# A change to a kernel

A Trainium2 kernel in raw Bass. Each change is traced through the code before it is run; then its result is given, and at the end why.

## The inputs

From the reference program:

~~~python
D_MODEL = 1024
BATCH = 1
SEQ = 1024
DEPTH = 1
RET_HEADS = 4
RET_QK_DIM = D_MODEL // RET_HEADS
RET_V_DIM = 2 * RET_QK_DIM
RET_QK_WIDTH = RET_HEADS * RET_QK_DIM
RET_V_WIDTH = RET_HEADS * RET_V_DIM
RET_CHUNK = 128
ROPE_BASE = 10000.0
LRU_WIDTH = D_MODEL
LRU_BLOCK = 256
LRU_BLOCKS = LRU_WIDTH // LRU_BLOCK
LRU_CONV = 4
LRU_C = 8.0
FFN_HIDDEN = ((8 * D_MODEL // 3 + 255) // 256) * 256
FFN_CONV = 3
NORM_EPS = 1e-6
GN_EPS = 1e-5
IN_SIZES = (RET_QK_WIDTH, RET_QK_WIDTH, RET_V_WIDTH, RET_V_WIDTH, LRU_WIDTH, LRU_WIDTH, D_MODEL, D_MODEL)
IN_WIDTH = sum(IN_SIZES)
SPLIT_POINTS = [int(v) for v in np.cumsum(IN_SIZES)[:-1]]
kernel_name = "hybrid_retention_rglru_convffn"
_drawn_inputs = setup_inputs
def setup_inputs(seed: int = 0) -> dict:
    key = jax.random.key(seed)
    ks = jax.random.split(key, 24)
    f = jnp.float32
    def nrm(k, shape, scale):
        return jax.random.normal(k, shape, f) * scale
    u = jax.random.uniform(ks[12], (DEPTH, LRU_WIDTH), f, 0.9, 0.999)
    a0 = u ** (1.0 / LRU_C)
    return {
        "x": nrm(ks[0], (BATCH, SEQ, D_MODEL), 1.0),
        "in_norm_g": 1.0 + nrm(ks[1], (DEPTH, D_MODEL), 0.02),
        "w_in": nrm(ks[2], (DEPTH, D_MODEL, IN_WIDTH), D_MODEL ** -0.5),
        "ret_gn_g": 1.0 + nrm(ks[3], (DEPTH, RET_V_WIDTH), 0.02),
        "w_ret_o": nrm(ks[4], (DEPTH, RET_V_WIDTH, D_MODEL), RET_V_WIDTH ** -0.5),
        "lru_conv_w": nrm(ks[5], (DEPTH, LRU_CONV, LRU_WIDTH), LRU_CONV ** -0.5),
        "lru_conv_b": nrm(ks[6], (DEPTH, LRU_WIDTH), 0.02),
        "lru_w_a": nrm(ks[7], (DEPTH, LRU_BLOCKS, LRU_BLOCK, LRU_BLOCK), LRU_BLOCK ** -0.5),
        "lru_b_a": nrm(ks[8], (DEPTH, LRU_BLOCKS, LRU_BLOCK), 0.02),
        "lru_w_i": nrm(ks[9], (DEPTH, LRU_BLOCKS, LRU_BLOCK, LRU_BLOCK), LRU_BLOCK ** -0.5),
        "lru_b_i": nrm(ks[10], (DEPTH, LRU_BLOCKS, LRU_BLOCK), 0.02),
        "lru_a_param": jnp.log(a0) - jnp.log1p(-a0),
        "w_rnn_o": nrm(ks[13], (DEPTH, LRU_WIDTH, D_MODEL), LRU_WIDTH ** -0.5),
        "w_out": nrm(ks[14], (DEPTH, D_MODEL, D_MODEL), D_MODEL ** -0.5),
        "ffn_norm_g": 1.0 + nrm(ks[15], (DEPTH, D_MODEL), 0.02),
        "w_up": nrm(ks[16], (DEPTH, D_MODEL, 2 * FFN_HIDDEN), D_MODEL ** -0.5),
        "ffn_conv_w": nrm(ks[17], (DEPTH, FFN_CONV, 2 * FFN_HIDDEN), FFN_CONV ** -0.5),
        "ffn_conv_b": nrm(ks[18], (DEPTH, 2 * FFN_HIDDEN), 0.02),
        "w_down": nrm(ks[19], (DEPTH, FFN_HIDDEN, D_MODEL), FFN_HIDDEN ** -0.5),
        "final_norm_g": 1.0 + nrm(ks[20], (D_MODEL,), 0.02),
    }
def setup_inputs(seed=0):
    import zlib
    import numpy as np
    out = dict(_drawn_inputs(seed))
    spreads = {}
    factors = {'in_norm_g': 3.117,
     'ret_gn_g': 8.0,
     'lru_b_a': 54.286,
     'lru_b_i': 40.632,
     'ffn_norm_g': 11.371,
     'ffn_conv_b': 11.302,
     'final_norm_g': 8.7,
     'lru_conv_b': 3.65}
    for name, (base, spread) in spreads.items():
        noise = np.random.default_rng([zlib.crc32(name.encode()), seed]).standard_normal(out[name].shape)
        drawn = base * np.exp(spread * noise) if base else spread * noise
        out[name] = __import__('jax').numpy.asarray(drawn.astype(out[name].dtype))
    for name, factor in factors.items():
        out[name] = (out[name] * factor).astype(out[name].dtype)
    return out
~~~

## The kernel

This version passes the check below. Parts that the changes do not touch are left out, as marked.

~~~python
import concourse.bass as bass
from concourse import mybir
F32 = mybir.dt.float32
F32R = mybir.dt.float32r
ALU = mybir.AluOpType
ACT = mybir.ActivationFunctionType
P = 128
D = 1024
S = 1024
KT = D // P
HALF = 512
HEADS = 4
CHUNK = 128
NCH = S // CHUNK
QK = 256
VD = 512
BC = 256
BE = KT * BC
IN_W = 10240
FFN = 2816
GROUPS = FFN // BC
LRU_BLOCKS = 4
NORM_EPS = 1e-6
GN_EPS = 1e-5
HI, LO = 0, 1
XR_PAIRS, GR_PAIRS, V_PAIRS, QK_PAIRS, G_PAIRS, M_PAIRS = (0, 2), (2, 4), (4, 8), (8, 12), (12, 16), (16, 20)
PAIR_RNNO = IN_W // BC // 2
PAIR_RETO = PAIR_RNNO + 2
PAIR_OUT = PAIR_RETO + HEADS
PAIR_FFN = PAIR_OUT + 2
COL = {XR_PAIRS: 6144, GR_PAIRS: 6144, V_PAIRS: 0, QK_PAIRS: -4096, G_PAIRS: -2048, M_PAIRS: 0}
PRM = {}
# ... lines 33 to 37 left out
PRM_W = _at
CON = {"vscale": 0, "gam": 4, "gam2": 8, "chunk": 12}
CON_W = 16
def build(nc, a):
    ds = bass.ds
    top = [nc.sbuf_base + (-nc.sbuf_base) % 64]
    def at(name, shape, dt, offset):
        n = 4
        for x in shape[1:]:
            n *= x
        assert offset + n <= nc.sbuf_top, (name, offset + n - nc.sbuf_top)
        return nc.alloc_sbuf_tensor_at(name, shape, dt, offset=offset), offset + n
    def fixed(name, shape, dt=F32):
        t, top[0] = at(name, shape, dt, top[0])
        return t
    raw = fixed("raw", [P, 2, BE])
# ... lines 54 to 62 left out
    A = top[0] + (-top[0]) % 64
    B = A + 64 * 1024
    C = B + 64 * 1024
# ... lines 66 to 107 left out
    ps = nc.alloc_psum_tensor("ps", [P, 8, HALF], F32)
    scr = nc.dram_tensor("scr", [IN_W, S], F32, kind="Internal").ap()
    scr_v = nc.dram_tensor("scr_v", [S, HEADS * VD], F32, kind="Internal").ap()
    scr_y = nc.dram_tensor("scr_y", [D, S], F32, kind="Internal").ap()
    scr_r = nc.dram_tensor("scr_r", [D, S], F32, kind="Internal").ap()
    ROW_Q, ROW_K, ROW_G, ROW_XC, ROW_GR, ROW_MR, ROW_MN = 0, 1024, 4096, 6144, 7168, 8192, 9216
# ... lines 114 to 123 left out
    sem = {n: nc.alloc_semaphore(n) for n in names}
    raw_in, w_hi, w_split, blk = ([sem[n + "0"], sem[n + "1"]] for n in ("raw", "whi", "wsp", "blk"))
    ost_ready, stored = [sem["ost0"], sem["ost1"]], [sem["sto0"], sem["sto1"]]
    def load_block(sp_, pair, slot, first, second):
        sp_.wait_ge(w_split[slot], pair + 1)
        for dst, src in (first, second):
            sp_.dma_start(dst, src).then_inc(raw_in[slot], 16)
    def load_columns(sp_, pair, slot, w, col):
        r = raw[:, slot, :].rearrange("p (k c) -> p k c", k=KT)
        v = w.rearrange("(k p) n -> p k n", p=P)
        load_block(sp_, pair, slot, *((r[:, 4 * q:4 * q + 4, :], v[:, 4 * q:4 * q + 4, ds(col, BC)]) for q in range(2)))
    def load_rows(sp_, pair, slot, w, row):
        r = raw[:, slot, :].rearrange("p (k c) -> p k c", k=2)
        load_block(sp_, pair, slot, *((r[:, k, :], w[ds(row + k * P, P), :]) for k in range(2)))
    def split_hi(act, pair, slot, n=BE):
        act.wait_ge(raw_in[slot], pair * 32 + 32)
        act.wait_ge(blk[slot], pair + 1)
        act.activation(ws[:, slot, HI, 0:n], raw[:, slot, 0:n], ACT.Copy).then_inc(w_hi[slot], 1)
    def split_lo(dve, pair, slot, n=BE):
        dve.wait_ge(w_hi[slot], pair + 1)
        dve.tensor_tensor(ws[:, slot, LO, 0:n], raw[:, slot, 0:n], ws[:, slot, HI, 0:n].bitcast(F32),
                          ALU.subtract).then_inc(w_split[slot], 1)
    def alone(eng):
        eng.sem_inc(sem["alone"], 1)
    def block_ready(pe, pair, slot):
        pe.wait_ge(w_split[slot], pair + 2)
    def split_after(f, eng, pair, slot):
        f(eng, pair, 1) if slot == 0 else f(eng, pair + 1, 0)
    def mm3(pe, out, w, x, first, last):
        pe.matmul(out, w(HI), x(HI), start=first, stop=False, skip_group_check=True)
        pe.matmul(out, w(HI), x(LO), start=False, stop=False, skip_group_check=True)
        return pe.matmul(out, w(LO), x(HI), start=False, stop=last, skip_group_check=True)
    def feature_jobs(pe, slot, src, bank0, before, done):
        w = ws[:, slot, :, :].rearrange("p a (k c) -> p a k c", k=KT)
        for job in range(4):
            half, m = job // 2, job % 2
            before(job)
            for k in range(KT):
                last = mm3(pe, ps[:, bank0 + job, :], lambda q: w[:, q, k, m * P:(m + 1) * P],
                           lambda q: src[:, q, k, half * HALF:(half + 1) * HALF], k == 0, k == KT - 1)
            last.then_inc(done if job < 3 else blk[slot], 1)
    def token_jobs(pe, slot, src, bank0, before, done):
        w = ws[:, slot, :, :].rearrange("p a (k c) -> p a k c", k=KT)
        for job in range(4):
            before(job)
            for t in (2 * job, 2 * job + 1):
                for k in range(KT):
                    last = mm3(pe, ps[:, bank0 + job, (t % 2) * BC:(t % 2 + 1) * BC],
                               lambda q: src[:, q, k, t * P:(t + 1) * P], lambda q: w[:, q, k, :],
                               k == 0, k == KT - 1)
            last.then_inc(done if job < 3 else blk[slot], 1)
    def norm_scale_act(act, src, waits, ss_sem, std_sem, out, half):
        for t in range(4 * half, 4 * half + 4):
            waits(t)
            act.activation(out(t), src[:, t, :], ACT.Square, accum_out=rms_ss[:, t:t + 1]).then_inc(ss_sem, 1)
        act.wait_ge(ss_sem, 4 * half + 4)
        cols = slice(4 * half, 4 * half + 4)
        act.activation(rms_rs[:, cols], rms_ss[:, cols], ACT.Sqrt, scale=1.0 / D,
                       bias=eps_norm[:, 0:1]).then_inc(std_sem, 1)
    def norm_apply_dve(dve, src, dst, std_sem, rs_sem, xn_sem, half):
        cols = slice(4 * half, 4 * half + 4)
        dve.wait_ge(std_sem, half + 1)
        dve.reciprocal(rms_rs[:, cols], rms_rs[:, cols]).then_inc(rs_sem, 1)
        dve.wait_ge(rs_sem, half + 1)
        for t in range(4 * half, 4 * half + 4):
            dve.tensor_scalar(dst[:, t, :], src[:, t, :], rms_rs[:, t:t + 1], None, ALU.mult).then_inc(xn_sem, 1)
    def turn_bank(n):
        return n if n < 8 else 4 + n % 4
# ... lines 192 to 202 left out
    def first_block(pe, slot_jobs, src_turn, sems):
        def before(job):
            if job == 0:
                pe.wait_ge(sems[2], 8)
            if job == 2:
                turn_pe(pe, range(8, 16), src_turn, *sems)
                pe.wait_ge(sems[2], 16)
        slot_jobs(before)
    def turn_hi(act, n, dst, g, ps_sem, hi_sem):
        half, k = n // 8, n % 8
        act.wait_ge(ps_sem, n + 1)
        act.activation(dst[:, HI, k, half * HALF:(half + 1) * HALF], ps[:, turn_bank(n), :], ACT.Copy,
                       scale=prm[:, g + k:g + k + 1]).then_inc(hi_sem, 1)
    def turn_lo(dve, n, dst, g, hi_sem, sp_sem):
        half, k = n // 8, n % 8
        cols = slice(half * HALF, (half + 1) * HALF)
        dve.wait_ge(hi_sem, n + 1)
        dve.scalar_tensor_tensor(out=dst[:, LO, k, cols], in0=ps[:, turn_bank(n), :], scalar=prm[:, g + k:g + k + 1],
                                 in1=dst[:, HI, k, cols].bitcast(F32), op0=ALU.mult, op1=ALU.subtract).then_inc(sp_sem, 1)
    eps_norm = sp[:, 6, 0:1]
    eps_gn = sp[:, 6, 1:2]
    rate = [sp[:, 3, :], sp[:, 4, :], sp[:, 5, :]]
    def reto_parts(h, j):
        if j == 0:
            return [(h - 1, 0, t) for t in (6, 7)]
        if j < 5:
            return [(h - 1, 1, 2 * (j - 1) + q) for q in range(2)]
        return [(h, 0, 2 * (j - 5) + q) for q in range(2)]
    def reto_number(hh, seg, t):
        return hh * 16 + (seg * 8 + t)
    def stage_base(lo):
        return 0 if lo == XR_PAIRS[0] else 4 * (G_PAIRS[0] - XR_PAIRS[1])
    def previous(h, j):
        return (h, j - 1) if j else (h - 1, 7)
    block = nc.Block()
    with block:
        @block.sync
        def _(sp_):
            x_t = a["x"].rearrange("b (t p) d -> p (b t) d", p=P)
            for t in range(KT):
# ... lines 243 to 247 left out
            w_in = a["w_in"][0]
            def section(pairs, lo=None):
                with sp_.Fori(pairs[0] if lo is None else lo, pairs[1]) as i:
                    for slot in range(2):
                        load_columns(sp_, i, slot, w_in, i * (2 * BC) + (slot * BC + COL[pairs]))
# ... lines 253 to 292 left out
                    for slot in range(2):
                        sp_.wait_ge(stored[slot], 16 * PAIR_RNNO)
                else:
                    sp_.wait_ge(sem["sg_used"], 4 * n)
                sp_.dma_start(stg[:, :, :], scr[ROW_MN + n * BC:ROW_MN + (n + 1) * BC, :].rearrange(
                    "(m p) s -> p m s", p=P)).then_inc(sem["sg_in"], 16)
            def load_reto(h):
                rows = a["w_ret_o"][0][ds(h * VD, VD), :].rearrange("(k p) n -> p k n", p=P)
                for slot in range(2):
                    r = raw[:, slot, :].rearrange("p (k c) -> p k c", k=4)
                    load_block(sp_, PAIR_RETO + h, slot,
                               *((r[:, 2 * q:2 * q + 2, :], rows[:, 2 * q:2 * q + 2, slot * HALF:(slot + 1) * HALF])
                                 for q in range(2)))
            for slot in range(2):
                sp_.wait_ge(blk[slot], PAIR_RNNO + 1)
            tokens = scr_v.rearrange("(c p) n -> p c n", p=P)
            def chunk_load(h, j):
                r = h * 8 + j
                slot = j % 2
                if not (isinstance(r, int) and r < 2):
                    sp_.wait_ge(sem["qsp"], r - 1)
                cols = slice(j * CHUNK, (j + 1) * CHUNK)
                for n, row in ((0, ROW_Q), (1, ROW_K)):
                    sp_.dma_start(qkv[:, slot, n * QK:(n + 1) * QK].rearrange("p (m c) -> p m c", m=2),
                                  scr[ds(h * QK + row, QK), cols].rearrange("(m p) c -> p m c", p=P)
                                  ).then_inc(sem[f"qr{slot}"], 16)
                sp_.dma_start(qkv[:, slot, 2 * QK:], tokens[:, j, ds(h * VD, VD)]).then_inc(sem[f"qr{slot}"], 16)
            def gate_load(h, j):
                r = h * 8 + j
                slot, cols = j % 2, slice(j * CHUNK, (j + 1) * CHUNK)
                if not (isinstance(r, int) and r < 2):
                    sp_.wait_ge(sem["y_done"], r - 1)
                sp_.dma_start(gch[:, slot, :, :], scr[ds(h * VD + ROW_G, VD), cols].rearrange("(m p) c -> p m c", p=P)
                              ).then_inc(sem[f"gr{slot}"], 16)
            chunk_load(0, 0)
            load_reto(0)
            for j in range(1, NCH):
                chunk_load(0, j)
                gate_load(0, j - 1)
            with sp_.Fori(1, HEADS) as h:
                for j in range(NCH):
                    chunk_load(h, j)
                    gate_load(*previous(h, j))
                    if j == 1:
                        load_reto(h)
            gate_load(HEADS - 1, 7)
            for slot in range(2):
                sp_.wait_ge(stored[slot], 16 * PAIR_RETO)
            w_o = a["w_out"][0]
            for n in range(16):
                half, t = n // 8, n % 8
# ... lines 344 to 351 left out
                if n == 5:
                    load_columns(sp_, PAIR_OUT, 1, w_o, BC)
            sp_.wait_ge(sem["acc"], 16 * HEADS)
            for t in range(0, KT, 4):
                sp_.dma_start(x1[:, t:t + 4, :], x_t[:, t:t + 4, :]).then_inc(sem["x_re"], 16)
# ... lines 357 to 380 left out
        def _(pool):
            pool.memset(sp[:, 6, 0:1], NORM_EPS).then_inc(sem["ini"], 1)
            pool.memset(sp[:, 6, 1:2], GN_EPS).then_inc(sem["ini"], 1)
            def store(pair, slot, dst):
                pool.wait_ge(ost_ready[slot], pair + 1)
                pool.dma_start(dst, ost[:, slot, :, :] if len(dst.shape) == 3 and dst.shape[1] == 2 else
                               ost[:, slot, :, :].rearrange("p m (t c) -> p (m t) c", c=BC)).then_inc(stored[slot], 16)
            def rows(pairs):
                with pool.Fori(*pairs) as i:
                    for slot in range(2):
                        store(i, slot, scr[ds(i * (2 * BC) + (slot * BC + COL[pairs]), BC), :].rearrange(
                            "(m p) s -> p m s", p=P))
# ... lines 393 to 402 left out
            rows(QK_PAIRS)
            rows(G_PAIRS)
            rows(M_PAIRS)
            for slot in range(2):
                pool.wait_ge(blk[slot], PAIR_RNNO + 1)
            pool.memset(yacc[:, :, :], 0.0).then_inc(sem["yz"], 1)
            for n in range(4):
                store(PAIR_RNNO + n // 2, n % 2, scr_r[n * BC:(n + 1) * BC, :].rearrange("(m p) s -> p m s", p=P))
            def lo_parts(h, j):
                r, slot = h * 8 + j, j % 2
                pool.wait_ge(sem["qhi"], r + 1)
                pool.tensor_tensor(qkvs[:, slot, LO, :], qkv[:, slot, :], qkvs[:, slot, HI, :].bitcast(F32),
                                   ALU.subtract).then_inc(sem["qsp"], 1)
            for j in range(NCH):
                lo_parts(0, j)
            with pool.Fori(1, HEADS) as h:
                for j in range(NCH):
                    lo_parts(h, j)
            for n in range(16):
                half, t = n // 8, n % 8
                pool.wait_ge(sem[f"mx_in{n % 4}"], 32 * (n // 4 + 1))
                pool.wait_ge(sem["acc"], 16 * (HEADS - 1) + 8 * half + t + 1)
                pool.tensor_tensor(msg[:, n % 4, :], msg[:, n % 4, :], yacc[:, t, half * HALF:(half + 1) * HALF],
                                   ALU.mult).then_inc(sem["mx_mul"], 1)
        @block.tensor
        def _(pe):
# ... lines 429 to 433 left out
            def evac_wait(pairs, i, slot):
                base = 0 if pairs in (XR_PAIRS, GR_PAIRS) else 8 * (G_PAIRS[0] - GR_PAIRS[1])
                return lambda job: pe.wait_ge(sem["evac"], i * 8 + (4 * slot + job + 1 - base))
            def section(pairs, lo=None):
                with pe.Fori(pairs[0] if lo is None else lo, pairs[1]) as i:
                    for slot in range(2):
                        block_ready(pe, i, slot)
                        feature_jobs(pe, slot, actv, 4 * slot, evac_wait(pairs, i, slot), sem["job"])
            block_ready(pe, 0, 0)
            first_block(pe, lambda before: feature_jobs(pe, 0, actv, 0, before, sem["job"]), xn_in, in_sems)
            block_ready(pe, 0, 1)
            feature_jobs(pe, 1, actv, 4, lambda job: None, sem["job"])
# ... lines 446 to 454 left out
                               sem["job"])
# ... lines 456 to 475 left out
                                                        i * 4 + (2 * slot + job // 2 + 1 - 4 * QK_PAIRS[0])), sem["job"])
# ... lines 477 to 481 left out
            for n in range(4):
                slot = n % 2
                block_ready(pe, PAIR_RNNO + n // 2, slot)
                feature_jobs(pe, slot, yr, 4 * slot,
                             lambda job: pe.wait_ge(sem["sg_used"], 4 * n - 7 + job) if n >= 2 else None, sem["job"])
            pe.wait_ge(sem["sg_used"], 16)
            def q_(slot, m):
                return lambda p: qkvs[:, slot, p, m * P:(m + 1) * P]
            def k_(slot, m):
                return lambda p: qkvs[:, slot, p, QK + m * P:QK + (m + 1) * P]
            def v_(slot):
                return lambda p: qkvs[:, slot, p, 2 * QK:]
            def scores(h, j):
                r, slot = h * 8 + j, j % 2
                pe.wait_ge(sem["qsp"], r + 1)
                if not (isinstance(r, int) and r < 2):
                    pe.wait_ge(sem["sc_mk"], r - 1)
                for m in range(2):
                    last = mm3(pe, ps[:, 0, slot * P:(slot + 1) * P], k_(slot, m), q_(slot, m), m == 0, m == 1)
                last.then_inc(sem["sc_ps"], 1)
                if not (isinstance(r, int) and r < 1):
                    pe.wait_ge(sem["km_done"], r)
                for p in range(2):
                    for m in range(2):
                        last = pe.transpose(ps[:, 1, p * QK + m * P:p * QK + (m + 1) * P],
                                            k_(slot, m)(p).bitcast(F32), ident[:, :])
                last.then_inc(sem["kt_ps"], 1)
            def outs(h, j):
                r, slot = h * 8 + j, j % 2
                pe.wait_ge(sem["sc_sp"], r + 1)
                if not (isinstance(r, int) and r < 1):
                    pe.wait_ge(sem["on_done"], r)
                last = mm3(pe, ps[:, 2, :], lambda p: scs[:, slot, p, :], v_(slot), True, j == 0)
                if j:
                    pe.wait_ge(sem["s_sp"], h * 7 + j)
                    for m in range(2):
                        last = mm3(pe, ps[:, 2, :], q_(slot, m), lambda p: sts[:, 1 - slot, p, m, :], False, m == 1)
                last.then_inc(sem["o_done"], 1)
            def update(h, j):
                r, slot = h * 8 + j, j % 2
                pe.wait_ge(sem["km_done"], r + 1)
                if not (isinstance(r, int) and r < 1):
                    pe.wait_ge(sem["t_done"], h * 7 + j)
                for m in range(2):
                    last = mm3(pe, ps[:, 3 + m, :], lambda p: ktm[:, slot, p, m * P:(m + 1) * P], v_(slot), True, True)
                last.then_inc(sem["u_ps"], 1)
            def reto(hh, seg, t):
                n = reto_number(hh, seg, t)
                slot = t // 4
                if t == 0:
                    pe.wait_ge(sem["y_sp"], hh * 8 + (4 * seg + 4))
                if t % 4 == 0 and seg == 0:
                    block_ready(pe, hh + PAIR_RETO, slot)
                if not (isinstance(n, int) and n < 2):
                    pe.wait_ge(sem["acc"], n - 1)
                w = ws[:, slot, :, :].rearrange("p a (k c) -> p a k c", k=4)
                for k in range(4):
                    last = mm3(pe, ps[:, 6 + t % 2, :], lambda p: w[:, p, k, (t % 4) * P:(t % 4 + 1) * P],
                               lambda p: yh[:, seg, p, k, :], k == 0, k == 3)
                last.then_inc(blk[slot] if seg == 1 and t % 4 == 3 else sem["reto"], 1)
            def turn_out(h, j):
                r, slot = h * 8 + j, j % 2
                pe.wait_ge(sem["on_done"], r + 1)
                if not (isinstance(r, int) and r < 1):
                    pe.wait_ge(sem["y_done"], r)
                for m in range(4):
                    last = pe.transpose(ps[:, 5, m * P:(m + 1) * P], on[:, slot, m * P:(m + 1) * P], ident[:, :])
                last.then_inc(sem["ont_ps"], 1)
            def step(h, j):
                first = isinstance(h, int)
                scores(h, j)
                if not (first and j == 0):
                    outs(*previous(h, j))
                if j < 7:
                    update(h, j)
                parts = [] if first and j < 5 else reto_parts(h, j)
                for n in parts[:1]:
                    reto(*n)
                if not (first and j == 0):
                    turn_out(*previous(h, j))
                for n in parts[1:]:
                    reto(*n)
            for j in range(NCH):
                step(0, j)
            with pe.Fori(1, HEADS) as h:
                for j in range(NCH):
                    step(h, j)
            outs(HEADS - 1, 7)
            reto(HEADS - 1, 0, 6)
            reto(HEADS - 1, 0, 7)
            turn_out(HEADS - 1, 7)
            for t in range(8):
                reto(HEADS - 1, 1, t)
            pe.wait_ge(sem["acc"], 16 * HEADS)
            for n in range(4):
                slot = n % 2
                block_ready(pe, PAIR_OUT + n // 2, slot)
                def before(job):
                    if n == 0 and job in (0, 2):
                        pe.wait_ge(sem["mx_sp"], 8 + 4 * job)
                    if n >= 2:
                        pe.wait_ge(sem["x1_done"], 4 * n - 7 + job)
                token_jobs(pe, slot, mix, 4 * slot, before, sem["job"])
            pe.wait_ge(sem["x1_done"], 16)
            ffn_sems = (sem["xn2"], sem["tr2_ps"], sem["n2_sp"])
            turn_pe(pe, range(8), xn1, *ffn_sems)
            def up(g, pair, slot, val):
                block_ready(pe, pair, slot)
                def before(job):
                    if not (isinstance(g, int) and g < 2):
                        pe.wait_ge(sem["d_add"], g * 16 + (8 + 4 * val + job + 1 - 32))
                feature_jobs(pe, slot, mix, 4 * val, before, sem["gv_job"])
# ... lines 594 to 610 left out
            def group(i, u):
                g = i * 2 + (1 + u) if not isinstance(i, int) else 2 * i + 1 + u
                c = 3 * u
                ps_ = [(i * 3 + (PAIR_FFN + 1 + (c + q) // 2), (c + q) % 2) for q in range(3)]
                up(g, *ps_[0], 0)
                up(g, *ps_[1], 1)
                down(g - 1, *ps_[2], u)
# ... lines 618 to 627 left out
        def _(act):
# ... lines 629 to 642 left out
            def job_wait(pair, slot, job):
                if job < 3:
                    act.wait_ge(sem["job"], pair * 6 + (3 * slot + job + 1))
                else:
                    act.wait_ge(blk[slot], pair + 2)
# ... lines 648 to 658 left out
            def evac_ost(i, slot, func, base):
                act.wait_ge(stored[slot], i * 16)
                for job in range(4):
                    half, m = job // 2, job % 2
                    job_wait(i, slot, job)
                    act.activation(ost[:, slot, m, half * HALF:(half + 1) * HALF], ps[:, 4 * slot + job, :],
                                   func).then_inc(sem["evac"], 1)
                act.wait_ge(sem["evac"], i * 8 + (4 * slot + 4 + 8 + base))
                act.sem_inc(ost_ready[slot], 1)
            def to_ost(lo, hi, func):
                with act.Fori(lo, hi) as i:
                    for slot in range(2):
                        split_after(split_hi, act, i, slot)
                        evac_ost(i, slot, func, 0)
# ... lines 673 to 676 left out
            def evac_v(i, slot, jobs):
                n = i - V_PAIRS[0]
                for job in jobs:
                    job_wait(i, slot, job)
                    act.activation(ost[:, slot, job // 2, (job % 2) * HALF:(job % 2 + 1) * HALF], ps[:, job, :], ACT.Copy,
                                   scale=con[:, n:n + 1]).then_inc(sem["v_evac"], 1)
                if 3 in jobs:
                    act.wait_ge(sem["v_evac"], 8 * n + 4 * slot + 4 + 4)
                    act.sem_inc(ost_ready[slot], 1)
# ... lines 686 to 736 left out
            for n in range(4):
                split_after(split_hi, act, PAIR_RNNO + n // 2, n % 2)
            def hi_parts(h, j):
                r, slot = h * 8 + j, j % 2
                act.wait_ge(sem[f"qr{slot}"], h * (48 * 4) + 48 * (j // 2 + 1))
                if not (isinstance(r, int) and r < 2):
                    act.wait_ge(sem["o_done"], r - 1)
                act.activation(qkvs[:, slot, HI, :], qkv[:, slot, :], ACT.Copy).then_inc(sem["qhi"], 1)
            def normalise(h, j):
                r, slot = h * 8 + j, j % 2
                act.wait_ge(sem["h_var"], r + 1)
                act.activation(hn[:, slot, 9:10], hn[:, slot, 8:9], ACT.Sqrt).then_inc(sem["h_std"], 1)
                if not (isinstance(r, int) and r < 2):
                    act.wait_ge(sem["ont_ps"], r - 1)
                act.wait_ge(sem["h_nb"], r + 1)
                act.activation(on[:, slot, :], ps[:, 2, :], ACT.Identity, scale=hn[:, slot, 11:12],
                               bias=hn[:, slot, 12:13]).then_inc(sem["on_done"], 1)
            def y_hi(h, j):
                r, slot = h * 8 + j, j % 2
                seg = j // 4
                act.wait_ge(sem["y_done"], r + 1)
                if j % 4 == 0 and not isinstance(h, int):
                    act.wait_ge(sem["acc"], h * 16 + (8 * seg - 8))
                if j % 4 == 0 and isinstance(h, int) and h > 0:
                    act.wait_ge(sem["acc"], h * 16 + 8 * seg - 8)
                act.activation(yh[:, seg, HI, :, (j % 4) * CHUNK:(j % 4 + 1) * CHUNK], ych[:, slot, :, :],
                               ACT.Copy).then_inc(sem["y_hi"], 1)
            def step(h, j, following):
                r, slot = h * 8 + j, j % 2
                first = isinstance(h, int)
                act.wait_ge(sem["kt_ps"], r + 1)
                act.activation(ktm[:, slot, :, :], ps[:, 1, :].rearrange("p (a c) -> p a c", a=2),
                               ACT.Copy).then_inc(sem["km_done"], 1)
                act.wait_ge(sem["sc_mk"], r + 1)
                act.activation(scs[:, slot, HI, :], sc[:, slot, :], ACT.Copy).then_inc(sem["sc_hi"], 1)
                if following:
                    hi_parts(*following)
                if not (first and j == 0):
                    normalise(*previous(h, j))
                if (j == 3 and not first) or j == 5:
                    split_hi(act, h + PAIR_RETO, 0 if j == 3 else 1)
                if j < 7:
                    act.wait_ge(sem["t_done"], h * 7 + (j + 1))
                    alone(act)
                    act.activation(sts[:, slot, HI, :, :], stt[:, :, :], ACT.Copy,
                                   scale=con[:, ds(h + CON["chunk"], 1)]).then_inc(sem["s_hi"], 1)
                if not (first and j == 0):
                    y_hi(*previous(h, j))
            hi_parts(0, 0)
            for j in range(7):
                step(0, j, (0, j + 1))
            with act.Fori(1, HEADS) as h:
                step(h - 1, 7, (h, 0))
                for j in range(7):
                    step(h, j, (h, j + 1))
            step(HEADS - 1, 7, None)
            normalise(HEADS - 1, 7)
            y_hi(HEADS - 1, 7)
            split_hi(act, PAIR_OUT, 0)
            for n in range(16):
                half, t = n // 8, n % 8
                act.wait_ge(sem["mx_f"], n + 1)
                act.activation(mix[:, HI, t, half * HALF:(half + 1) * HALF], mxf[:, n % 2, :],
                               ACT.Copy).then_inc(sem["mx_hi"], 1)
                if n == 7:
                    split_hi(act, PAIR_OUT, 1)
            for n in range(1, 4):
                split_after(split_hi, act, PAIR_OUT + n // 2, n % 2)
            for half in range(2):
                norm_scale_act(act, x1, lambda t: act.wait_ge(sem["x1_done"], 12 + t // 2 + 1), sem["ss2"], sem["std2"],
                               lambda t: xn1[:, t, :], half)
                for n in range(8 * half, 8 * half + 8):
                    turn_hi(act, n, mix, PRM["ffn_g"], sem["tr2_ps"], sem["n2_hi"])
# ... lines 810 to 820 left out
            def silu_gate(g):
                for m in range(2):
                    act.wait_ge(sem["conv_done"], g * 4 + (m + 1))
                    act.activation(gt[:, m, :], gt[:, m, :], ACT.Silu).then_inc(sem["g_silu"], 1)
            def act_hi(g, hslot):
                act.wait_ge(sem["a_mul"], g + 1)
                if not (isinstance(g, int) and g < 2):
                    act.wait_ge(sem["d_add"], g * 16 - 16)
                act.activation(hact[:, hslot, HI, :, :], vt[:, :, :], ACT.Copy).then_inc(sem["a_hi"], 1)
# ... lines 830 to 851 left out
            def row_complete(t):
                act.wait_ge(sem["d_add"], 16 * (GROUPS - 1) + 2 * t + 2)
                if t >= 2:
                    act.wait_ge(sem["ss3"], t - 1)
# ... lines 856 to 862 left out
        def _(dve):
# ... lines 864 to 875 left out
            def job_wait(pair, slot, job):
                if job < 3:
                    dve.wait_ge(sem["job"], pair * 6 + (3 * slot + job + 1))
                else:
                    dve.wait_ge(blk[slot], pair + 2)
            def stage_ready(i, slot, m, base):
                dve.wait_ge(sem["evac"], i * 8 + (4 * slot + 3 + m + 8 - base))
# ... lines 883 to 917 left out
            def small(ins):
                ins.then_inc(sem["l_st"], 1)
                spn[0] += 1
                dve.wait_ge(sem["l_st"], spn[0])
# ... lines 922 to 1003 left out
            for n in range(4):
# ... lines 1005 to 1015 left out
                dve.sem_inc(ost_ready[slot], 1)
            def stats(h, j):
                r, slot = h * 8 + j, j % 2
                dve.wait_ge(sem["o_done"], r + 1)
                dve.bn_stats(hn[:, slot, 0:6], ps[:, 2, :]).then_inc(sem["h_st"], 1)
                dve.wait_ge(sem["h_st"], r + 1)
                alone(dve)
                dve.bn_aggr(hn[:, slot, 6:8], hn[:, slot, 0:6]).then_inc(sem["h_ag"], 1)
                dve.wait_ge(sem["h_ag"], r + 1)
                dve.tensor_scalar(hn[:, slot, 8:9], hn[:, slot, 7:8], con[:, ds(h + CON["gam2"], 1)], eps_gn[:, 0:1],
                                  ALU.mult, ALU.add).then_inc(sem["h_var"], 1)
            def coefficients(h, j):
                r, slot = h * 8 + j, j % 2
                dve.wait_ge(sem["h_std"], r + 1)
                dve.reciprocal(hn[:, slot, 10:11], hn[:, slot, 9:10]).then_inc(sem["h_rec"], 1)
                dve.wait_ge(sem["h_rec"], r + 1)
                dve.tensor_scalar(hn[:, slot, 11:12], hn[:, slot, 10:11], con[:, ds(h + CON["gam"], 1)], None,
                                  ALU.mult).then_inc(sem["h_rs"], 1)
                dve.wait_ge(sem["h_rs"], r + 1)
                dve.scalar_tensor_tensor(out=hn[:, slot, 12:13], in0=hn[:, slot, 6:7], scalar=-1.0,
                                         in1=hn[:, slot, 11:12], op0=ALU.mult, op1=ALU.mult).then_inc(sem["h_nb"], 1)
            def gate(h, j):
                r, slot = h * 8 + j, j % 2
                if not (isinstance(r, int) and r < 2):
                    dve.wait_ge(sem["y_sp"], r - 1)
                dve.wait_ge(sem["ont_ps"], r + 1)
                dve.wait_ge(sem[f"gr{slot}"], h * 64 + 16 * (j // 2 + 1))
                dve.tensor_tensor(ych[:, slot, :, :], ps[:, 5, :].rearrange("p (m c) -> p m c", m=4), gch[:, slot, :, :],
                                  ALU.mult).then_inc(sem["y_done"], 1)
            def gate_lo(h, j):
                r, slot = h * 8 + j, j % 2
                seg, cols = j // 4, slice((j % 4) * CHUNK, (j % 4 + 1) * CHUNK)
                dve.wait_ge(sem["y_hi"], r + 1)
                dve.tensor_tensor(yh[:, seg, LO, :, cols], ych[:, slot, :, :], yh[:, seg, HI, :, cols].bitcast(F32),
                                  ALU.subtract).then_inc(sem["y_sp"], 1)
            def accumulate(hh, seg, t):
                if seg == 1 and t % 4 == 3:
                    dve.wait_ge(blk[t // 4], hh + (PAIR_RETO + 2))
                else:
                    dve.wait_ge(sem["reto"], hh * 14 + (8 * seg + t + 1 - (seg == 1 and t > 3)))
                cols = slice(seg * HALF, (seg + 1) * HALF)
                dve.tensor_tensor(yacc[:, t, cols], yacc[:, t, cols], ps[:, 6 + t % 2, :], ALU.add).then_inc(sem["acc"], 1)
            def step(h, j):
                r, slot = h * 8 + j, j % 2
                first = isinstance(h, int)
                before = not (first and j == 0)
                parts = [] if first and j < 5 else reto_parts(h, j)
                dve.wait_ge(sem["sc_ps"], r + 1)
                if not (first and j < 2):
                    dve.wait_ge(sem["sc_sp"], r - 1)
                dve.tensor_tensor(sc[:, slot, :], ps[:, 0, slot * P:(slot + 1) * P], mask[:, :],
                                  ALU.mult).then_inc(sem["sc_mk"], 1)
                dve.wait_ge(sem["sc_hi"], r + 1)
                dve.tensor_tensor(scs[:, slot, LO, :], sc[:, slot, :], scs[:, slot, HI, :].bitcast(F32),
                                  ALU.subtract).then_inc(sem["sc_sp"], 1)
                if before:
                    stats(*previous(h, j))
                    coefficients(*previous(h, j))
                if j < 7:
                    if not (first and j == 0):
                        dve.wait_ge(sem["s_sp"], h * 7 + j)
                    dve.wait_ge(sem["u_ps"], h * 7 + (j + 1))
                    if j:
                        for m in range(2):
                            last = dve.scalar_tensor_tensor(out=stt[:, m, :], in0=stt[:, m, :],
                                                            scalar=con[:, ds(h + CON["chunk"], 1)],
                                                            in1=ps[:, 3 + m, :], op0=ALU.mult, op1=ALU.add)
                    else:
                        last = dve.tensor_copy(stt[:, :, :], ps[:, 3:5, :])
                    last.then_inc(sem["t_done"], 1)
                for n in parts[:1]:
                    accumulate(*n)
                if (j == 3 and not first) or j == 5:
                    split_lo(dve, h + PAIR_RETO, 0 if j == 3 else 1)
                if j < 7:
                    dve.wait_ge(sem["s_hi"], h * 7 + (j + 1))
                    dve.scalar_tensor_tensor(out=sts[:, slot, LO, :, :], in0=stt[:, :, :],
                                             scalar=con[:, ds(h + CON["chunk"], 1)],
                                             in1=sts[:, slot, HI, :, :].bitcast(F32), op0=ALU.mult,
                                             op1=ALU.subtract).then_inc(sem["s_sp"], 1)
                if before:
                    gate(*previous(h, j))
                for n in parts[1:]:
                    accumulate(*n)
                if before:
                    gate_lo(*previous(h, j))
            dve.wait_ge(sem["yz"], 1)
            for j in range(NCH):
                step(0, j)
            with dve.Fori(1, HEADS) as h:
                for j in range(NCH):
                    step(h, j)
            stats(HEADS - 1, 7)
            coefficients(HEADS - 1, 7)
            accumulate(HEADS - 1, 0, 6)
            accumulate(HEADS - 1, 0, 7)
            gate(HEADS - 1, 7)
            gate_lo(HEADS - 1, 7)
            def mixed(n):
                dve.wait_ge(sem["mx_mul"], n + 1)
                if n >= 2:
                    dve.wait_ge(sem["mx_sp"], n - 1)
                dve.tensor_tensor(mxf[:, n % 2, :], msg[:, n % 4, :], mrb[:, n % 4, :], ALU.add).then_inc(sem["mx_f"], 1)
            def mixed_lo(n):
                half, t = n // 8, n % 8
                cols = slice(half * HALF, (half + 1) * HALF)
                dve.wait_ge(sem["mx_hi"], n + 1)
                dve.tensor_tensor(mix[:, LO, t, cols], mxf[:, n % 2, :], mix[:, HI, t, cols].bitcast(F32),
                                  ALU.subtract).then_inc(sem["mx_sp"], 1)
            for t in range(8):
                accumulate(HEADS - 1, 1, t)
                mixed(t)
                if t:
                    mixed_lo(t - 1)
            split_lo(dve, PAIR_OUT, 0)
            for n in range(8, 16):
                mixed(n)
                mixed_lo(n - 1)
                if n == 9:
                    split_lo(dve, PAIR_OUT, 1)
            mixed_lo(15)
            dve.wait_ge(sem["x_re"], 32)
            for n in range(4):
                pair, slot = PAIR_OUT + n // 2, n % 2
                if n:
                    split_after(split_lo, dve, pair, slot)
                for job in range(4):
                    if job < 3:
                        dve.wait_ge(sem["job"], 6 * PAIR_RETO + 3 * n + job + 1)
                    else:
                        dve.wait_ge(blk[slot], pair + 2)
                    o = x1[:, 2 * job:2 * job + 2, n * BC:(n + 1) * BC]
# ... lines 1148 to 1167 left out
            def multiply(g):
                dve.wait_ge(sem["g_silu"], g * 2 + 2)
                dve.wait_ge(sem["conv_done"], g * 4 + 4)
                dve.tensor_tensor(vt[:, :, :], vt[:, :, :], gt[:, :, :], ALU.mult).then_inc(sem["a_mul"], 1)
            def act_lo(g, hslot):
                dve.wait_ge(sem["a_hi"], g + 1)
                dve.tensor_tensor(hact[:, hslot, LO, :, :], vt[:, :, :], hact[:, hslot, HI, :, :].bitcast(F32),
                                  ALU.subtract).then_inc(sem["a_sp"], 1)
# ... lines 1176 to 1214 left out
            def finish(t):
                dve.wait_ge(sem["std3"], t + 1)
                dve.reciprocal(rms_rs[:, t:t + 1], rms_rs[:, t:t + 1]).then_inc(sem["rs3"], 1)
                dve.wait_ge(sem["rs3"], t + 1)
                dve.scalar_tensor_tensor(out=x1[:, t, :], in0=x1[:, t, :], scalar=rms_rs[:, t:t + 1], in1=gbc[:, :],
                                         op0=ALU.mult, op1=ALU.mult).then_inc(sem["out_t"], 1)
# ... lines 1221 to 1226 left out
def kernel(**inputs):
# ... lines 1228 to 1233 left out
    def dram_in(name, array):
        arrays[name] = np.ascontiguousarray(array)
        aps[name] = nc.dram_tensor(name, array.shape, F32, kind="ExternalInput").ap()
    for name in ("x", "w_in", "w_ret_o", "lru_w_a", "lru_w_i", "w_rnn_o", "w_out", "w_up", "w_down"):
        dram_in(name, get[name])
    def columns(v):
        return v.reshape(-1, P).T
    def tap_columns(w):
        taps, ch = w.shape
        return w.reshape(taps, ch // P, P).transpose(2, 1, 0).reshape(P, -1)
# ... lines 1244 to 1261 left out
    aps["out"] = nc.dram_tensor("out", (1, S, D), F32, kind="ExternalOutput").ap()
# ... lines 1263 to 1266 left out
~~~

## The check

Each version is built for the chip and then run in the instruction-level simulator with its race detector on. The run must end, and the outputs must be finite and agree with the reference within bounds. A version can fail by a data race, a semaphore race, a deadlock, NaN or inf, wrong values, a read of memory that it has not written, or a refusal by the build. The simulator fills memory that was never written with NaN and refuses most reads of bytes that still belong to an earlier tile.

## Change 1, to the kernel above

~~~diff
--- before.py
+++ after.py
@@ -232,8 +232,8 @@
         return hh * 16 + (seg * 8 + t)
     def stage_base(lo):
         return 0 if lo == XR_PAIRS[0] else 4 * (G_PAIRS[0] - XR_PAIRS[1])
-    def previous(h, j):
-        return (h, j - 1) if j else (h - 1, 7)
+    def previous(h, j, n=1):
+        return (h, j - n) if j >= n else (h - 1, j - n + NCH)
     block = nc.Block()
     with block:
         @block.sync
@@ -296,13 +296,12 @@
                     sp_.wait_ge(sem["sg_used"], 4 * n)
                 sp_.dma_start(stg[:, :, :], scr[ROW_MN + n * BC:ROW_MN + (n + 1) * BC, :].rearrange(
                     "(m p) s -> p m s", p=P)).then_inc(sem["sg_in"], 16)
-            def load_reto(h):
+            def load_reto(h, slot):
                 rows = a["w_ret_o"][0][ds(h * VD, VD), :].rearrange("(k p) n -> p k n", p=P)
-                for slot in range(2):
-                    r = raw[:, slot, :].rearrange("p (k c) -> p k c", k=4)
-                    load_block(sp_, PAIR_RETO + h, slot,
-                               *((r[:, 2 * q:2 * q + 2, :], rows[:, 2 * q:2 * q + 2, slot * HALF:(slot + 1) * HALF])
-                                 for q in range(2)))
+                r = raw[:, slot, :].rearrange("p (k c) -> p k c", k=4)
+                load_block(sp_, PAIR_RETO + h, slot,
+                           *((r[:, 2 * q:2 * q + 2, :], rows[:, 2 * q:2 * q + 2, slot * HALF:(slot + 1) * HALF])
+                             for q in range(2)))
             for slot in range(2):
                 sp_.wait_ge(blk[slot], PAIR_RNNO + 1)
             tokens = scr_v.rearrange("(c p) n -> p c n", p=P)
@@ -325,16 +324,19 @@
                 sp_.dma_start(gch[:, slot, :, :], scr[ds(h * VD + ROW_G, VD), cols].rearrange("(m p) c -> p m c", p=P)
                               ).then_inc(sem[f"gr{slot}"], 16)
             chunk_load(0, 0)
-            load_reto(0)
-            for j in range(1, NCH):
+            chunk_load(0, 1)
+            for slot in range(2):
+                load_reto(0, slot)
+            gate_load(0, 0)
+            for j in range(2, NCH):
                 chunk_load(0, j)
                 gate_load(0, j - 1)
             with sp_.Fori(1, HEADS) as h:
                 for j in range(NCH):
                     chunk_load(h, j)
                     gate_load(*previous(h, j))
-                    if j == 1:
-                        load_reto(h)
+                    if j in (1, 2):
+                        load_reto(h, j - 1)
             gate_load(HEADS - 1, 7)
             for slot in range(2):
                 sp_.wait_ge(stored[slot], 16 * PAIR_RETO)
@@ -406,8 +408,10 @@
             for slot in range(2):
                 pool.wait_ge(blk[slot], PAIR_RNNO + 1)
             pool.memset(yacc[:, :, :], 0.0).then_inc(sem["yz"], 1)
-            for n in range(4):
+            def store_rnno(n):
                 store(PAIR_RNNO + n // 2, n % 2, scr_r[n * BC:(n + 1) * BC, :].rearrange("(m p) s -> p m s", p=P))
+            for n in range(3):
+                store_rnno(n)
             def lo_parts(h, j):
                 r, slot = h * 8 + j, j % 2
                 pool.wait_ge(sem["qhi"], r + 1)
@@ -415,6 +419,8 @@
                                    ALU.subtract).then_inc(sem["qsp"], 1)
             for j in range(NCH):
                 lo_parts(0, j)
+                if j == 1:
+                    store_rnno(3)
             with pool.Fori(1, HEADS) as h:
                 for j in range(NCH):
                     lo_parts(h, j)
@@ -550,35 +556,34 @@
             def step(h, j):
                 first = isinstance(h, int)
                 scores(h, j)
+                if not (first and j < 2):
+                    turn_out(*previous(h, j, 2))
                 if not (first and j == 0):
                     outs(*previous(h, j))
                 if j < 7:
                     update(h, j)
-                parts = [] if first and j < 5 else reto_parts(h, j)
-                for n in parts[:1]:
-                    reto(*n)
-                if not (first and j == 0):
-                    turn_out(*previous(h, j))
-                for n in parts[1:]:
+                for n in [] if first and j < 5 else reto_parts(h, j):
                     reto(*n)
             for j in range(NCH):
                 step(0, j)
             with pe.Fori(1, HEADS) as h:
                 for j in range(NCH):
                     step(h, j)
+            turn_out(HEADS - 1, 6)
             outs(HEADS - 1, 7)
             reto(HEADS - 1, 0, 6)
+            turn_out(HEADS - 1, 7)
             reto(HEADS - 1, 0, 7)
-            turn_out(HEADS - 1, 7)
             for t in range(8):
                 reto(HEADS - 1, 1, t)
-            pe.wait_ge(sem["acc"], 16 * HEADS)
             for n in range(4):
                 slot = n % 2
                 block_ready(pe, PAIR_OUT + n // 2, slot)
                 def before(job):
                     if n == 0 and job in (0, 2):
                         pe.wait_ge(sem["mx_sp"], 8 + 4 * job)
+                    if n == 1 and job == 0:
+                        pe.wait_ge(sem["acc"], 16 * HEADS)
                     if n >= 2:
                         pe.wait_ge(sem["x1_done"], 4 * n - 7 + job)
                 token_jobs(pe, slot, mix, 4 * slot, before, sem["job"])
@@ -769,6 +774,8 @@
                                ACT.Copy).then_inc(sem["km_done"], 1)
                 act.wait_ge(sem["sc_mk"], r + 1)
                 act.activation(scs[:, slot, HI, :], sc[:, slot, :], ACT.Copy).then_inc(sem["sc_hi"], 1)
+                if not (first and j < 2):
+                    y_hi(*previous(h, j, 2))
                 if following:
                     hi_parts(*following)
                 if not (first and j == 0):
@@ -780,26 +787,26 @@
                     alone(act)
                     act.activation(sts[:, slot, HI, :, :], stt[:, :, :], ACT.Copy,
                                    scale=con[:, ds(h + CON["chunk"], 1)]).then_inc(sem["s_hi"], 1)
-                if not (first and j == 0):
-                    y_hi(*previous(h, j))
             hi_parts(0, 0)
+            hi_parts(0, 1)
             for j in range(7):
-                step(0, j, (0, j + 1))
+                step(0, j, (0, j + 1) if j else None)
             with act.Fori(1, HEADS) as h:
                 step(h - 1, 7, (h, 0))
                 for j in range(7):
                     step(h, j, (h, j + 1))
             step(HEADS - 1, 7, None)
+            y_hi(HEADS - 1, 6)
             normalise(HEADS - 1, 7)
-            y_hi(HEADS - 1, 7)
-            split_hi(act, PAIR_OUT, 0)
             for n in range(16):
                 half, t = n // 8, n % 8
+                if n == 1:
+                    y_hi(HEADS - 1, 7)
                 act.wait_ge(sem["mx_f"], n + 1)
                 act.activation(mix[:, HI, t, half * HALF:(half + 1) * HALF], mxf[:, n % 2, :],
                                ACT.Copy).then_inc(sem["mx_hi"], 1)
-                if n == 7:
-                    split_hi(act, PAIR_OUT, 1)
+                if n == 5:
+                    split_hi(act, PAIR_OUT, 0)
             for n in range(1, 4):
                 split_after(split_hi, act, PAIR_OUT + n // 2, n % 2)
             for half in range(2):
@@ -1058,18 +1065,22 @@
             def step(h, j):
                 r, slot = h * 8 + j, j % 2
                 first = isinstance(h, int)
-                before = not (first and j == 0)
                 parts = [] if first and j < 5 else reto_parts(h, j)
                 dve.wait_ge(sem["sc_ps"], r + 1)
                 if not (first and j < 2):
                     dve.wait_ge(sem["sc_sp"], r - 1)
                 dve.tensor_tensor(sc[:, slot, :], ps[:, 0, slot * P:(slot + 1) * P], mask[:, :],
                                   ALU.mult).then_inc(sem["sc_mk"], 1)
+                if not (first and j < 2):
+                    gate(*previous(h, j, 2))
                 dve.wait_ge(sem["sc_hi"], r + 1)
                 dve.tensor_tensor(scs[:, slot, LO, :], sc[:, slot, :], scs[:, slot, HI, :].bitcast(F32),
                                   ALU.subtract).then_inc(sem["sc_sp"], 1)
-                if before:
+                if not (first and j == 0):
                     stats(*previous(h, j))
+                if not (first and j < 2):
+                    gate_lo(*previous(h, j, 2))
+                if not (first and j == 0):
                     coefficients(*previous(h, j))
                 if j < 7:
                     if not (first and j == 0):
@@ -1093,24 +1104,14 @@
                                              scalar=con[:, ds(h + CON["chunk"], 1)],
                                              in1=sts[:, slot, HI, :, :].bitcast(F32), op0=ALU.mult,
                                              op1=ALU.subtract).then_inc(sem["s_sp"], 1)
-                if before:
-                    gate(*previous(h, j))
                 for n in parts[1:]:
                     accumulate(*n)
-                if before:
-                    gate_lo(*previous(h, j))
             dve.wait_ge(sem["yz"], 1)
             for j in range(NCH):
                 step(0, j)
             with dve.Fori(1, HEADS) as h:
                 for j in range(NCH):
                     step(h, j)
-            stats(HEADS - 1, 7)
-            coefficients(HEADS - 1, 7)
-            accumulate(HEADS - 1, 0, 6)
-            accumulate(HEADS - 1, 0, 7)
-            gate(HEADS - 1, 7)
-            gate_lo(HEADS - 1, 7)
             def mixed(n):
                 dve.wait_ge(sem["mx_mul"], n + 1)
                 if n >= 2:
@@ -1122,17 +1123,26 @@
                 dve.wait_ge(sem["mx_hi"], n + 1)
                 dve.tensor_tensor(mix[:, LO, t, cols], mxf[:, n % 2, :], mix[:, HI, t, cols].bitcast(F32),
                                   ALU.subtract).then_inc(sem["mx_sp"], 1)
+            gate(HEADS - 1, 6)
+            stats(HEADS - 1, 7)
+            gate_lo(HEADS - 1, 6)
+            coefficients(HEADS - 1, 7)
+            mixed(0)
+            accumulate(HEADS - 1, 0, 6)
+            gate(HEADS - 1, 7)
+            mixed(1)
+            mixed_lo(0)
+            gate_lo(HEADS - 1, 7)
+            accumulate(HEADS - 1, 0, 7)
             for t in range(8):
                 accumulate(HEADS - 1, 1, t)
-                mixed(t)
-                if t:
-                    mixed_lo(t - 1)
-            split_lo(dve, PAIR_OUT, 0)
-            for n in range(8, 16):
+                mixed(t + 2)
+                mixed_lo(t + 1)
+                if t == 4:
+                    split_lo(dve, PAIR_OUT, 0)
+            for n in range(10, 16):
                 mixed(n)
                 mixed_lo(n - 1)
-                if n == 9:
-                    split_lo(dve, PAIR_OUT, 1)
             mixed_lo(15)
             dve.wait_ge(sem["x_re"], 32)
             for n in range(4):
~~~

### Trace

1. The diff, hunk by hunk.
 - `previous(h, j, n=1)`: index arithmetic.
 - Sync: `load_reto(h, slot)` does one slot; the prologue becomes chunk 0, chunk 1, reto 0/0, reto 0/1, gate (0,0); the loop does reto slot 0 at j=1 and slot 1 at j=2. `raw`, `raw_in`.
 - Pool: `store_rnno(3)` moves after `lo_parts(0, 1)`. `ost`, `stored`.
 - PE: `turn_out` lags two chunks and sits after `scores`; both reto parts follow `update`; the tail is reordered; the wait `acc >= 64` moves to n=1, job 0. Banks 5, 6, 7, 0-3, 4-7.
 - ACT: `y_hi` lags two; `hi_parts(0, 1)` is early; the tail moves `y_hi(3, 7)` to n=1, PAIR_OUT slot 0 to n=5, slot 1 to the n loop.
 - DVE: `gate` and `gate_lo` lag two; the tail interleaves `mixed`; `split_lo(PAIR_OUT, 1)` leaves the loop.

2. `previous`. For (1,0,2): j-2+8=6 of h-1. For (1,1,2): 7 of h-1. With n=1, j=0: (h-1, 7). All correct.

3. Is PAIR_OUT slot 1 split once? On ACT the loop is `for n in range(1, 4): split_after(split_hi, act, PAIR_OUT + n // 2, n % 2)`. `split_after` with slot 0 gives f(pair, 1); with slot 1 gives f(pair+1, 0). n=1: (PAIR_OUT+1, 0). n=2: (PAIR_OUT+1, 1). n=3: (PAIR_OUT+2, 0). So (PAIR_OUT, 1) came only from the removed `if n == 7`, unless the loop starts at 0. The diff leaves `range(1, 4)` as context. On DVE, `for n in range(4)` has `if n: split_after(split_lo, ...)`, also skipping n=0. No hunk changes that line.

4. Does anything else split it? The ACT tail after the change has only `split_hi(act, PAIR_OUT, 0)` at n=5. The DVE tail has only `split_lo(dve, PAIR_OUT, 0)` at t=4. No printed line splits (PAIR_OUT, 1), and the tail hunks are printed in full. What follows? PE at n=1 runs `block_ready(pe, PAIR_OUT, 1)`, waiting for `w_split[1] >= PAIR_OUT + 2`.

5. The values of `w_split[1]`. `split_lo` at pair p increments by one after waiting `w_hi[slot] >= p+1`. `load_block` at pair p waits `w_split[slot] >= p+1` and `block_ready` at p waits p+2, so the count is p+1 before the split of pair p and p+2 after. Before (PAIR_OUT, 1), `w_split[1]` = PAIR_OUT+1. `w_hi[slot] >= pair+1` in `split_lo` fits: `w_hi` is p before and p+1 after the split of pair p.

6. Following the skipped split. ACT n=1 asks for (PAIR_OUT+1, 0): it needs `raw_in[0] >= (PAIR_OUT+1)*32+32` and `blk[0] >= PAIR_OUT+2`, the latter from PE job 3 of n=0. That can come. ACT n=2 asks for (PAIR_OUT+1, 1): `raw_in[1] >= (PAIR_OUT+1)*32+32`. Sync's `load_block` for (PAIR_OUT+1, 1) waits `w_split[1] >= PAIR_OUT+2`. It has only PAIR_OUT+1. It also needs `blk[1] >= PAIR_OUT+2`, which PE posts only after n=1, and PE waits there for `w_split[1] >= PAIR_OUT+2`. DVE after n=0's `x1` work runs n=1's `split_after`, then job waits of PE's second block, which never comes. Thus PE, Sync, ACT and DVE stand still, provided the count really is PAIR_OUT+1.

7. Could an earlier duplicate supply the increment? In the retention part, for each h, DVE runs `split_lo(dve, h + PAIR_RETO, 0 if j == 3 else 1)` when `(j == 3 and not first) or j == 5`. For h=0, `first` holds, so the j==3 split of slot 0 is absent there; (PAIR_RETO, 0) comes from `split_after` at n=3 of the rnno loop, which gives (PAIR_RNNO+2, 0) = (PAIR_RETO, 0). So the rnno loop on ACT, n=0..3, gives (RNNO,1), (RNNO+1,0), (RNNO+1,1), (RETO,0). In the same pattern the out loop with n=0 would give (PAIR_OUT,1). Since the loop starts at 1, that was the explicit split. No duplicate exists; slot 1 is split four times in retention at j=5, for pairs RETO..RETO+3 = PAIR_OUT-1.

8. Correction check on step 3's DVE loop: the condition `if n:` is printed context in the old kernel; the diff's last hunk ends at `for n in range(4):`, and no later hunk appears. The ACT hunk prints `for n in range(1, 4):` as context. So both engines omit n=0 consistently.

9. Is there an earlier fault? Steady state of the lagged transposes. PE at r: `turn_out` of r-2 waits `on_done >= r-1` and `y_done >= r-2`. ACT's `normalise` of r-2 ran in step r-1, waiting `h_nb >= r-1` and `ont_ps >= r-3`; DVE's coefficients of r-2 ran in step r-1. The gate at DVE step r for r-2 waits `ont_ps >= r-1`, which PE posts after `scores` r; `scores` r waits `km_done >= r`, from ACT step r-1. Those are backward references, with no cycle.

10. DVE step r, `gate` before `wait sc_hi`: ACT posts `sc_hi` after `sc_mk` and `kt_ps`, both independent of this gate. `y_hi` of r-2 waits `y_done >= r-1`, then `gate_lo` waits `y_hi >= r-1`; before it ACT waits nothing from DVE's later lines. At j%4 the overwrite of `yh` is at (h, j=0): `acc >= h*16-8` means segment 0 of h-1. That y_hi runs in ACT step (h, 2); DVE accumulates (h-1, 0, 6..7) in step (h, 0). It closes. For j=4, in step (h, 6): `acc >= 16h`; segment 1 of h-1 finishes with j=4. It closes.

11. Reto at j=5 uses seg 0 of h, needing `y_sp >= 8h+4`: chunk 3's `gate_lo` runs in DVE step 5 before the accumulate. It closes. At j=1, segment 1 of h-1 needs `y_sp >= 8h`; chunk 7's `gate_lo` runs in DVE step (h, 1). It closes.

12. Prologue Sync. Reto slot 1 at h=0 waits `w_split[1] >= PAIR_RETO+1`, from the rnno splits; PE's scores need only chunks. `store_rnno(3)` after `lo_parts(0, 1)`: `hi_parts(0, 1)` waits `qr1` only, since r=1 <2. Sync issues chunk 1 before the reto loads. Then `chunk_load(0, 2)` waits `qsp >= 1`. Closes.

13. In the loop, reto slot 0 at j=1 waits `w_split[0] >= PAIR_RETO+h+1`, met by the split of the previous head's block. Slot 1 at j=2 waits for the j=5 split of h-1, past. Closes.

14. The tail before the hang. `mixed(2)` waits `mx_sp >= 1`, from `mixed_lo(0)`. `mixed_lo(0)` needs ACT n=0; `gate_lo(3, 7)` needs `y_hi(3, 7)` at ACT n=1 before its `mx_f` wait. In order. Pool's product n=0 needs `acc >= 49`, that is (3,0,0), done at step (3, 5); product n=1 needs 50, (3,0,1), also done. Product 2 needs 51 from (3,0,2), done. Product t+2 for t=6, n=8, needs `acc >= 57`, (3,1,0), done. `split_lo(PAIR_OUT, 0)` at t=4 needs ACT n=5's split, after `mx_f >= 6`; DVE has done `mixed(6)` by then. But `split_hi` waits `blk[0] >= PAIR_OUT+1`, posted by reto (3,1,3). PE reaches it since DVE accumulated t=0 and t=1. Closes.

15. PE's n=0 uses banks 0-3 with `mx_sp` waits of 8 and 16; readers of banks 0-2 and 3-4 are finished by then. PE then stops at n=1's `block_ready`. DVE finishes `mixed_lo(15)` and stops at the latest in n=1's job 0 wait.

16. Weighing. The lost split of (PAIR_OUT, 1) is certain on every schedule: the only producers of its `w_hi[1]` and `w_split[1]` increments went with `if n == 7` and `if n == 9`, and both remaining loops skip n=0. No earlier fault was found in the lagged transposes. The one reservation is that `if n:` and `range(1, 4)` are read as unchanged, as printed. The forecast is a hang with PE at `block_ready(pe, PAIR_OUT, 1)`, Sync at the next slot 1 load, and ACT and DVE behind them.

Verdict before the run: it deadlocks (chance of passing: 4 in 100).

### Result

The version failed with a data race.

~~~text
PsumBankConflict: PSUM bank conflict (core 0): PE WRITE(ps) and the earlier DVE READ(ps) both use PSUM bank 0, partitions 0-31, and nothing orders them: the earlier instruction is DVE instruction #312 and engine PE is only synchronized with DVE instructions through #311.
Prior Instruction I-9054 : DVE TensorTensor wait:S[sc_ps]>=1 out=[dt.float32@sc_85_set:[[256, 128], [1, 128]]] in=[dt.float32@ps_set:[[4096, 128], [1, 128]], dt.float32@mask_54_set:[[128, 128], [1, 128]]] op=AluOpType.mult  update:S[sc_mk]++1
Current Instruction I-3431 :  PE Matmult wait:S[qsp]>=2 out=[dt.float32@ps_set+128:[[4096, 128], [1, 128]]] in=[dt.float32r@qkvs_80_set+2048:[[4096, 128], [1, 128]], dt.float32r@qkvs_80_set+2304:[[4096, 128], [1, 128]]] start_tensor_calc=True stop_tensor_calc=False tile_size=(128, 128) tile_position=(0, 0) 
~~~

## Trying a fix

PE's write waits `qsp` >= 2, so it is `scores(0, 1)` in bank 0. The unordered DVE read is the `sc_mk` product of chunk 0, which waited `sc_ps` >= 1. `scores` only waits `sc_mk` >= r - 1, and nothing for r < 2. The missing edge used to run through ACT: `hi_parts(0, 1)` followed its `sc_mk` >= 1 wait, and `qsp` carried that on. The added `hi_parts(0, 1)` before step 0 removes it. Columns differ, but the bank is shared. PE must therefore see `sc_mk` >= r before chunk r; a wait in `scores` supplies this and keeps the early split. Steps 3 to 6 also hold: (PAIR_OUT, 1) is never split. Both loops must take n=0, whose `split_after` names exactly that pair and slot.

~~~diff
--- before.py
+++ after.py
@@ -501,6 +501,6 @@
                 r, slot = h * 8 + j, j % 2
                 pe.wait_ge(sem["qsp"], r + 1)
-                if not (isinstance(r, int) and r < 2):
-                    pe.wait_ge(sem["sc_mk"], r - 1)
+                if not (isinstance(r, int) and r < 1):
+                    pe.wait_ge(sem["sc_mk"], r)
                 for m in range(2):
                     last = mm3(pe, ps[:, 0, slot * P:(slot + 1) * P], k_(slot, m), q_(slot, m), m == 0, m == 1)
@@ -808,5 +808,5 @@
                 if n == 5:
                     split_hi(act, PAIR_OUT, 0)
-            for n in range(1, 4):
+            for n in range(4):
                 split_after(split_hi, act, PAIR_OUT + n // 2, n % 2)
             for half in range(2):
@@ -1148,6 +1148,5 @@
             for n in range(4):
                 pair, slot = PAIR_OUT + n // 2, n % 2
-                if n:
-                    split_after(split_lo, dve, pair, slot)
+                split_after(split_lo, dve, pair, slot)
                 for job in range(4):
                     if job < 3:
~~~

DVE's product of chunk r - 1 needs nothing that PE issues from the scores of chunk r on, so the `sc_mk` >= r wait orders bank 0 without a cycle. The n=0 splits give `w_split[1]` its PAIR_OUT + 2; ACT reaches them after `mx_hi` 16, and DVE before its first output job. The risk left is in the left-out address map and Sync lines: early `mixed` writes or the early chunk 1 load may share bytes with live buffers. A pass is more likely than not. Chance of passing: 70 in 100.

The patched version passed the check.

The run confirms that the three hunks together pass; the version was not run on a chip. No run tested hunk 1 or the two split hunks alone, and the hang itself was never seen. The patch cures the race: from chunk 2 on, `qsp` already implied the new `sc_mk` wait, so only chunk 1 gains an order. It gives up the overlap of the mask product of chunk 0 with the scores of chunk 1, and keeps the early `hi_parts(0, 1)`.

## Why change 1 failed

The deciding rule is in the message and in the Trainium skill's PSUM page: two engines must not use one bank and quadrant at once, disjoint columns included. ACT's order protected these lines before; `km_done` follows only `kt_ps`. On a chip, an overlap of the two would raise collision error 1004, mostly with wrong reads. For the split, the rule is that each `block_ready` needs its own `split_lo`.

The trace in hindsight. Step 12 is where the race was missed, though the facts it states hold. It noted "`hi_parts(0, 1)` waits `qr1` only, since r=1 <2" and closed after testing only whether the queues could advance, as if moving the call earlier removed no order. Step 9 likewise tested the chunk loop for cycles and never asked what keeps PE off bank 0 while DVE reads it.

The hang of steps 3 to 8 is sound by the printed code, but it lies far later and was not run: the race stopped the version first. Step 16's "No earlier fault was found in the lagged transposes" did not cover the moved prologue call. Step 1's "slot 1 to the n loop" was false: the diff deletes the (PAIR_OUT, 1) split and adds it nowhere, as step 3 then found. The patched version has that split again on both engines.

To carry over. When a producer call is hoisted above a wait on its own engine, list every later wait that had implied that one, and check each access to a shared PSUM bank by bank and quadrant rather than by column, including the first trips whose waits are skipped.
